# A change to a kernel

A Trainium2 kernel in raw Bass. Each change is traced through the code before it is run; then its result is given, and at the end why.

## The inputs

From the reference program:

~~~python
D_MODEL = 1024
BATCH = 1
SEQ = 256
DEPTH = 1
DEC_BATCH = 1
DEC_SEQ = 1024
PAST_LEN = 512
GRID_W = 64
D_MIX = D_MODEL
D_FOURIER = D_MIX // 2
N_FOURIER_GROUPS = 4
FOURIER_GROUP_W = D_FOURIER // N_FOURIER_GROUPS
D_RET = D_MIX - D_FOURIER
N_RET_HEADS = 4
HEAD_DIM = D_RET // N_RET_HEADS
CHUNK = 128
N_EXPERTS = 16
EC_CAPACITY_FACTOR = 2
D_EXPERT_FF = 2816
ROPE_BASE = 10000.0
EPS = 1e-6
D_IN_PROJ = D_FOURIER + 5 * D_RET
LOG_GAMMA_FWD = np.log(1.0 - 2.0 ** (-5.0 - np.arange(N_RET_HEADS))).astype(np.float32)
LOG_GAMMA_BWD = np.log(1.0 - 2.0 ** (-5.5 - np.arange(N_RET_HEADS))).astype(np.float32)
kernel_name = "hybrid_fnet_retention_ec_moe_diffusion_step"
_drawn_inputs = setup_inputs
def setup_inputs(seed: int = 0) -> dict:
    key = jax.random.key(seed)
    ks = jax.random.split(key, 20)
    f32 = jnp.float32
    nrm = lambda k, shape, s: jax.random.normal(k, shape, f32) * s
    return {
        "x_prompt": nrm(ks[0], (BATCH, SEQ, D_MODEL), 1.0),
        "x_sample": nrm(ks[1], (DEC_BATCH, DEC_SEQ, D_MODEL), 1.0),
        "state_ret": nrm(ks[2], (DEC_BATCH, DEPTH, 2, N_RET_HEADS, HEAD_DIM, HEAD_DIM), 0.5),
        "c": nrm(ks[3], (DEC_BATCH, D_MODEL), 1.0),
        "c_ctx": nrm(ks[4], (D_MODEL,), 1.0),
        "norm1_g": 1.0 + nrm(ks[5], (DEPTH, D_MODEL), 0.01),
        "norm2_g": 1.0 + nrm(ks[6], (DEPTH, D_MODEL), 0.01),
        "final_g": 1.0 + nrm(ks[7], (D_MODEL,), 0.01),
        "w_mod": nrm(ks[8], (DEPTH, D_MODEL, 6 * D_MODEL), D_MODEL ** -0.5),
        "b_mod": nrm(ks[9], (DEPTH, 6 * D_MODEL), 0.01),
        "w_in": nrm(ks[10], (DEPTH, D_MODEL, D_IN_PROJ), D_MODEL ** -0.5),
        "w_fmix": nrm(ks[11], (DEPTH, N_FOURIER_GROUPS, FOURIER_GROUP_W, FOURIER_GROUP_W), FOURIER_GROUP_W ** -0.5),
        "w_out": nrm(ks[12], (DEPTH, D_MIX, D_MODEL), D_MIX ** -0.5),
        "w_router": nrm(ks[13], (DEPTH, D_MODEL, N_EXPERTS), D_MODEL ** -0.5),
        "w_gate": nrm(ks[14], (DEPTH, N_EXPERTS, D_MODEL, D_EXPERT_FF), D_MODEL ** -0.5),
        "w_up": nrm(ks[15], (DEPTH, N_EXPERTS, D_MODEL, D_EXPERT_FF), D_MODEL ** -0.5),
        "w_down": nrm(ks[16], (DEPTH, N_EXPERTS, D_EXPERT_FF, D_MODEL), D_EXPERT_FF ** -0.5),
    }
def setup_inputs(seed=0):
    import zlib
    import numpy as np
    out = dict(_drawn_inputs(seed))
    spreads = {}
    factors = {'norm1_g': 4.282, 'norm2_g': 4.21, 'final_g': 5.737}
    for name, (base, spread) in spreads.items():
        noise = np.random.default_rng([zlib.crc32(name.encode()), seed]).standard_normal(out[name].shape)
        drawn = base * np.exp(spread * noise) if base else spread * noise
        out[name] = __import__('jax').numpy.asarray(drawn.astype(out[name].dtype))
    for name, factor in factors.items():
        out[name] = (out[name] * factor).astype(out[name].dtype)
    return out
~~~

## The kernel

This version passes the check below. Parts that the changes do not touch are left out, as marked.

~~~python
import numpy as np
import concourse.bass as bass
from concourse import mybir
from contextlib import ExitStack
F32 = mybir.dt.float32
F32R = mybir.dt.float32r
I32 = mybir.dt.int32
U32 = mybir.dt.uint32
ALU = mybir.AluOpType
ACT = mybir.ActivationFunctionType
AX = mybir.AxisListType
P = 128
D = 1024
NK = D // P
N_S, N_P = 1024, 256
N = N_S + N_P
TS, TP = N_S // P, N_P // P
T = TS + TP
H = 4
DIN = 3072
E = 16
FF = 2816
CS, CP = 2 * N_S // E, 2 * N_P // E
C = CS + CP
W_STEP = 256
STEPS = FF // W_STEP
# ... lines 27 to 64 left out
def build(nc, io, stop_after="G"):
    ctx = ExitStack()
    with ctx:
        def sem(name):
            sems.append(nc.alloc_semaphore(name=name))
            return sems[-1]
# ... lines 71 to 75 left out
        catT = io["catT"] if "catT" in io else nc.dram_tensor("catT", [D, N], F32).ap()
# ... lines 77 to 86 left out
        def waits(eng, *pairs):
            pairs = [(sm, v if isinstance(v, int) else eng.to_reg(v)) for sm, v in pairs]
            eng.wait_ge(a_const, 16)
            for sm, v in pairs:
                eng.wait_ge(sm, v)
# ... lines 92 to 95 left out
        with ExitStack() as c:
# ... lines 97 to 117 left out
            with nc.Block() as block:
# ... lines 119 to 183 left out
                def _(dve):
# ... lines 185 to 194 left out
                    for m in range(2):
                        gm = vecT[:, 48 + 8 * m:56 + 8 * m].unsqueeze(2).broadcast_to([P, NK, 2])
                        dve.scalar_tensor_tensor(scaleA[:, m, :, :], modT[:, 1 + 3 * m, :, :], 1.0, gm,
                                                 ALU.add, ALU.mult).then_inc(a_scale, 1)
                    dve.wait_ge(a_scale, 2)
                    for n, (k, g) in enumerate(groups):
# ... lines 201 to 205 left out
                        dve.tensor_scalar(hfull[:, n % 2, 0:b - a], tps[n % 3][:, 0:b - a],
                                          scaleA[:, 0, k, r:r + 1], modT[:, 0, k, r:r + 1],
                                          ALU.mult, ALU.add).then_inc(a_full, 1)
        with ExitStack() as c:
            NG = 4
# ... lines 211 to 255 left out
            nc.clear_and_free_semaphores([sm for sm in sems if sm.name.startswith("a_") and sm not in (a_const, *a_x)])
# ... lines 257 to 262 left out
            with nc.Block() as block:
                @block.sync
                def _(sp):
                    for dst, src in ((mask, "c_mask"), (qdec, "c_qdec"), (kdec, "c_kdec"), (sdec, "c_sdec")):
                        sp.dma_start(dst[:], io[src]).then_inc(b_tab, 16)
                    sp.dma_start(rope[:], io["c_rope"].rearrange("(t p) a c -> p t a c", p=P)).then_inc(b_tab, 16)
                    for sm in b_yout:
                        sp.sem_inc(sm, 16)
                    sp.sem_inc(b_finout, 32)
                    def row_tile(h, k, gates, use):
                        lo, hi = (4, 6) if gates else (1, 4)
                        sp.wait_ge(b_hi, use + 1)
                        sp.wait_ge(b_lo, use + 1)
                        dst = raw[:, k % NG, 0:P * (hi - lo)].rearrange("p (s c) -> p s c", c=P)
                        sp.dma_start(dst, w_in[k, :, lo:hi, bass.ds(h * P, P)]).then_inc(b_raw[k % NG], 16)
                    def first_states(h):
                        for d, at in ((0, 0), (1, TS - 1)):
                            src = state_in[0, 0, d, bass.ds(h, 1), :, :].rearrange("a p e -> p (a e)")
                            sp.dma_start(S[:, at, d, :], src).then_inc(b_s0, 16)
# ... lines 282 to 284 left out
                    def body(h, last):
                        for k in range(NK):
                            row_tile(h, k, True, NK + 2 * NK * h + k)
                        for g in range(T + 4):
                            if g < NK and not last:
                                row_tile(h + 1, g, False, 2 * NK * (h + 1) + g)
                            if g == 4:
                                sp.wait_ge(b_fin, h + 1)
                                for d in range(2):
                                    dst = state_out[0, 0, d, bass.ds(h, 1), :, :].rearrange("a p e -> p (a e)")
                                    sp.dma_start(dst, fin[:, d, :]).then_inc(b_finout, 16)
                            if g >= 4:
                                j = g - 4
                                t = ORDER[j]
                                waits(sp, (b_yc, 1 + T * h + j + 1))
                                dst = catT[bass.ds((H + h) * P, P), t * P:(t + 1) * P]
                                sp.dma_start(dst, yT[:, j % 2, :]).then_inc(b_yout[j % 2], 16)
# ... lines 302 to 305 left out
                    for sm in b_yout:
                        sp.wait_ge(sm, 16 + 16 * H * T // 2)
                    sp.wait_ge(b_finout, 32 + 32 * H)
                @block.tensor
                def _(pe):
                    pe.wait_ge(a_const, 16)
                    for sm, n in ((b_att, 2), (b_u, 2), (b_yt, 2)):
                        pe.sem_inc(sm, n)
# ... lines 314 to 382 left out
                def _(act):
                    for sm, n in ((b_hi, NG), (b_gate, 2), (b_trc, 1), (b_yc, 1)):
                        act.sem_inc(sm, n)
                    def split_hi(h, k, gates):
                        act.wait_ge(b_raw[k % NG], 16 * (4 * h + (2 if gates else 0) + k // NG + 1))
                        dst, cols = (wg[0], 256) if gates else (wq[0], 384)
                        act.activation(dst[:, k, :], raw[:, k % NG, 0:cols], ACT.Copy).then_inc(b_hi, 1)
# ... lines 390 to 392 left out
                    def body(h, last):
                        for s in range(T + 1):
                            if s < T:
                                act.wait_ge(b_proj, 2 * T * h + s + 1)
                                act.activation(p[:, s, :], proj[s % 2][:, 0:3 * P], ACT.Copy).then_inc(b_qkv, 1)
                                waits(act, (b_qkv, T * h + s + 1), (b_u, T * h + s + 1))
                                for d in range(2):
                                    op = act.activation(vdec[:, s % 2, d, :], p[:, s, 2 * P:3 * P], ACT.Copy,
                                                        scale=kdec[:, bass.ds(h, 1), d])
# ... lines 402 to 404 left out
                            if s >= 1:
# ... lines 406 to 409 left out
                                act.activation(qkT[:, t % 2, :, :].rearrange("p a c -> p (a c)"), tp[:, 0:2 * P],
                                               ACT.Copy).then_inc(b_trc, 1)
                        for g in range(T + 3):
# ... lines 413 to 419 left out
                            if g >= 3:
# ... lines 421 to 423 left out
                                act.activation(yT[:, j % 2, :], yps[:, 0:P], ACT.Copy).then_inc(b_yc, 1)
                    heads(act, body)
                @block.vector
                def _(dve):
                    for sm, n in ((b_lo, NG), (b_ud, 1), (b_atm, 1), (b_z, 2)):
                        dve.sem_inc(sm, n)
                    def split_lo(h, k, gates):
                        dve.wait_ge(b_hi, NG + 2 * NK * h + (NK if gates else 0) + k + 1)
# ... lines 432 to 437 left out
                    def body(h, last):
                        sd = [sdec[:, bass.ds(h, 1), d] for d in range(2)]
                        for s in range(T + 2):
# ... lines 441 to 450 left out
                            if 1 <= s <= T:
# ... lines 452 to 466 left out
                                if t == TS + 1:
                                    dve.scalar_tensor_tensor(fin[:, 0, :], S[:, t, 0, :], sd[0], uf, ALU.mult, ALU.add)
                                    dve.scalar_tensor_tensor(fin[:, 1, :], ub, sd[1], fin[:, 1, :],
                                                             ALU.mult, ALU.add).then_inc(b_fin, 1)
                                    op = dve.tensor_copy(S[:, t - 1, 1, :], ub)
                                op.then_inc(b_ud, 1)
                            if s >= 2:
# ... lines 474 to 476 left out
                                dve.tensor_tensor(AT[:, t, :, :], att[:, 0:P].unsqueeze(1).broadcast_to([P, 2, P]), m,
                                                  ALU.mult).then_inc(b_atm, 1)
                        dve.wait_ge(b_ud, 1 + T * h + T)
                        for n in range(TS - 1):
# ... lines 481 to 483 left out
                            dve.scalar_tensor_tensor(S[:, t - 1, 1, :], S[:, t, 1, :], sd[1], S[:, t - 1, 1, :],
                                                     ALU.mult, ALU.add).then_inc(b_sb, 1)
                        for j in range(T + 1):
                            if j < T:
# ... lines 488 to 491 left out
                                waits(dve, (b_st, T * h + j + 1))
# ... lines 493 to 508 left out
                def _(gp):
                    for sm, n in ((b_rope, 1), (b_qtd, 2), (b_zg, T), (b_y, 2)):
                        gp.sem_inc(sm, n)
                    gp.wait_ge(b_tab, 5 * 16)
                    def body(h, last):
                        for s in range(T + 1):
                            if s < TS:
# ... lines 516 to 520 left out
                                gp.tensor_tensor(out[:, :, 1, :], cs[:, :, 1, :], sn[:, :, 0, :],
                                                 ALU.add).then_inc(b_rope, 1)
                            if s >= 1:
                                t = s - 1
                                waits(gp, (b_trc, 1 + T * h + t + 1))
                                qd = qdec[:, bass.ds(h, 1), :, :].rearrange("p a d c -> p (a d) c")
                                gp.tensor_tensor(qTd[:, t, :, :], qkT[:, t % 2, 0, :].unsqueeze(1).broadcast_to([P, 2, P]),
                                                 qd, ALU.mult).then_inc(b_qtd, 1)
                        for j in range(T + 1):
                            if j < T:
                                waits(gp, (b_mv, T * h + j + 1))
                                gp.tensor_scalar(var[:, j % 2, :], mv[:, j % 2, :, 1], EPS, None, ALU.add).then_inc(b_var, 1)
                                gp.wait_ge(b_var, T * h + j + 1)
                                gp.tensor_tensor(rs[:, j % 2, :], var[:, j % 2, :], nhalf[:, 0:2], ALU.pow).then_inc(b_rs, 1)
                            if j >= 1:
# ... lines 536 to 539 left out
                                gp.tensor_tensor(zi, zi, p[:, ORDER[i], 0:2 * P], ALU.mult).then_inc(b_zg, 1)
                                gp.wait_ge(b_zg, T + T * h + i + 1)
                                gp.wait_ge(b_yt, T * h + i + 1)
                                gp.tensor_tensor(ysb[:, i % 2, :], z[:, i % 2, 0, :], z[:, i % 2, 1, :],
                                                 ALU.add).then_inc(b_y, 1)
                    heads(gp, body)
        with ExitStack() as c:
            NG = 4
# ... lines 548 to 574 left out
            with nc.Block() as block:
                @block.sync
                def _(sp):
                    sp.dma_start(chan[:], io["c_chan"]).then_inc(c_tab, 16)
                    sp.dma_start(wmix[:], io["w_fmix"][0].rearrange("g w v -> w g v")).then_inc(c_tab, 16)
                    sp.sem_inc(c_out, 16)
# ... lines 581 to 600 left out
                def _(pe):
# ... lines 602 to 611 left out
                    def mix(g):
                        m = M[:, bass.ds(g, 1), :, :].rearrange("p g a v -> p (g a) v")
                        pe.wait_ge(c_fold, g + 1)
                        for n in range(6):
# ... lines 616 to 624 left out
                            if n == 3:
                                waits(pe, (c_yd, g + 1), (c_ya, g + 1))
# ... lines 627 to 660 left out
                def _(act):
                    for sm, n in ((c_hi, NG), (c_ut, 3), (c_za, 1), (c_ya, 1)):
                        act.sem_inc(sm, n)
                    def split_hi(g):
                        for k in range(NK):
# ... lines 666 to 668 left out
                            act.activation(w[0][:, k, :], raw[:, k % NG, :], ACT.Copy).then_inc(c_hi, 1)
                    def take_u(g):
                        for q, (a, b) in enumerate(token_groups):
                            act.wait_ge(c_up, 3 * g + q + 1)
                            act.activation(UT[:, a:b], up[q][:, 0:b - a], ACT.Copy).then_inc(c_ut, 1)
                    def tiles(g):
                        for n in (0, 2, 4):
                            copy_z(act, lambda o, i: act.activation(o, i, ACT.Copy), g, n, c_za)
                            if n == 2:
                                act.wait_ge(c_row, g + 1)
                                act.activation(Zrow[:], pm[0:1, 384:512], ACT.Copy).then_inc(c_rowc, 1)
                    def finish(g):
                        act.wait_ge(c_pos, g + 1)
                        act.activation(Bs[:], pb[:], ACT.Copy).then_inc(c_bs, 1)
                        act.wait_ge(c_out, 16 * (g + 1))
                        act.activation(yf[:, 512:513], pm[:, 256:257], ACT.Copy)
                        act.activation(yf[:, N_S:N], pm[:, 0:N_P], ACT.Copy).then_inc(c_ya, 1)
                    split_hi(0)
                    for i in range(2):
                        act.wait_ge(c_m, 2 * i + 2)
                        act.activation(M[:, 2 * i:2 * i + 2, :, :].rearrange("p g a v -> p (g a v)"), zp[i][:],
                                       ACT.Copy).then_inc(c_mc, 1)
# ... lines 691 to 701 left out
                def _(dve):
                    for sm, n in ((c_lo, NG), (c_zd, 1), (c_yd, 1)):
                        dve.sem_inc(sm, n)
# ... lines 705 to 738 left out
        gates = [sb("gate1", [P, 2, D]), sb("gate2", [P, 2, D])]
        with ExitStack() as c:
# ... lines 741 to 780 left out
            with nc.Block() as block:
                @block.sync
                def _(sp):
                    for sm in d_st:
                        sp.sem_inc(sm, 32)
# ... lines 786 to 792 left out
                    def step(n, slot):
                        if inside(n, 0):
                            if not isinstance(n, int) or n >= 2:
                                sp.wait_ge(d_x1, n - 1)
                            if isinstance(n, int) and n >= TS:
                                src = io["x_prompt"][0, (n - TS) * P:(n - TS + 1) * P, :]
                            else:
                                src = io["x_sample"][0, bass.ds(n * P, P), :]
                            sp.dma_start(xt[:, slot, :], src).then_inc(d_x[slot], 16)
# ... lines 802 to 807 left out
                        if inside(n, -1):
                            sp.wait_ge(d_xn, n)
                            for dst, src in ((acc, x1), (xn2, xn)):
                                sp.dma_start(dst[bass.ds((n - 1) * P, P), :], src[:, 1 - slot, :]).then_inc(d_st[1 - slot], 16)
                    schedule(sp, step)
                    for sm in d_st:
                        sp.wait_ge(sm, 32 + 32 * T // 2)
                @block.tensor
                def _(pe):
                    pe.sem_inc(d_mm, 2)
                    pe.sem_inc(d_tr, 2)
                    pe.sem_inc(d_lg, 2)
# ... lines 820 to 829 left out
                    def step(n, slot):
                        if inside(n, 0):
                            pe.wait_ge(d_clo, 2 + n + 1)
                            pe.wait_ge(d_gx, n + 1)
                            for half in range(2):
                                for k in range(NK):
                                    for a, b in ((0, 0), (0, 1), (1, 0)):
                                        mm = pe.matmul(ops[slot][:, half * 512:(half + 1) * 512], ca[a][:, slot, k, :],
                                                       wo[b][:, k, half * 512:(half + 1) * 512],
                                                       start=(k == 0 and a == b), stop=(k == NK - 1 and a == 1))
                            mm.then_inc(d_mm, 1)
                        if inside(n, -2):
# ... lines 842 to 849 left out
                            for k in range(NK):
                                mm = pe.matmul(lg[:, 0:E], h2T[:, slot, k, :], wr[:, k, :], start=(k == 0), stop=(k == NK - 1))
# ... lines 852 to 854 left out
                def _(act):
                    for sm, n in ((d_chi, 2), (d_h2, 1), (d_lc, 1)):
                        act.sem_inc(sm, n)
                    for k in range(NK):
                        act.wait_ge(d_raw[k % NW], 16 * (k // NW + 1))
                        act.activation(wo[0][:, k, :], rawo[:, k % NW, :], ACT.Copy).then_inc(d_hi, 1)
                        if k % 2:
                            act.wait_ge(d_bc, NK * (k // 2 + 1))
                            act.activation(gates[k // 4][:, k // 2 % 2, :], ops[k // 2 % 2][:], ACT.Copy).then_inc(d_bcc, 1)
                    def split(m, slot):
                        act.wait_ge(d_cat[slot], 8 * (m - slot) + 16)
                        act.wait_ge(d_mm, m + 1)
                        act.activation(ca[0][:, slot, :, :], rawc[:, slot, :, :], ACT.Copy).then_inc(d_chi, 1)
                    split(0, 0)
                    def step(n, slot):
# ... lines 870 to 875 left out
                        if inside(n, -2):
# ... lines 877 to 879 left out
                            for k in range(NK):
                                op = act.activation(h2T[:, slot, k, :], trs[:, k * P:(k + 1) * P], ACT.Identity,
                                                    bias=modT[:, 3, k, r:r + 1], scale=scaleA[:, 1, k, r:r + 1])
                            op.then_inc(d_h2, 1)
                            waits(act, (d_lg, 2 + t + 1))
                            act.activation(L[:, bass.ds(t, 1), :], lg[:, 0:E].unsqueeze(1), ACT.Copy).then_inc(d_lc, 1)
                    schedule(act, step)
                @block.vector
                def _(dve):
                    dve.sem_inc(d_clo, 2)
                    dve.sem_inc(d_gx, 2)
                    dve.memset(ones[:], 1.0).then_inc(d_ones, 1)
                    for k in range(NK):
                        for n in range(4 * k, 4 * k + 4):
# ... lines 894 to 896 left out
                            dve.tensor_scalar(diag[:, n % 2, :], ident[:], modT[:, which, n % NK, r:r + 1], None,
                                              ALU.mult).then_inc(d_diag, 1)
# ... lines 899 to 907 left out
                    def step(n, slot):
                        if inside(n, 1):
                            split(n + 1, 1 - slot)
                        if inside(n, -1):
# ... lines 912 to 914 left out
                            dve.tensor_tensor(x1[:, at, :], ops[at][:], gates[0][:, r, :],
                                              ALU.mult).then_inc(d_gx, 1)
                            dve.wait_ge(d_rs, t + 1)
                            dve.tensor_scalar(xn[:, at, :], x1[:, at, :], rs[:, at, :], None, ALU.mult).then_inc(d_xn, 1)
                    schedule(dve, step)
                @block.gpsimd
                def _(gp):
                    def step(n, slot):
                        if inside(n, -1):
# ... lines 924 to 926 left out
                            gp.tensor_tensor(x1[:, at, :], x1[:, at, :], xt[:, at, :], ALU.add).then_inc(d_x1, 1)
                            waits(gp, (d_sq, t + 1))
                            gp.tensor_scalar(ss[:, at, :], ss[:, at, :], 1.0 / D, EPS, ALU.mult, ALU.add).then_inc(d_ms, 1)
# ... lines 930 to 934 left out
        with ExitStack() as c:
            mx = sb("mx", [P, T], F32, c)
            sm_ = sb("sm", [P, T], F32, c)
# ... lines 938 to 946 left out
            ROUNDS = CS // 8
            with nc.Block() as block:
# ... lines 949 to 962 left out
                def _(dve):
# ... lines 964 to 969 left out
                    own(dve.tensor_tensor(L[:], L[:], mx[:].unsqueeze(2).broadcast_to([P, T, E]), ALU.subtract))
                    own(dve.memset(affP[:], -1.0))
                    dve.wait_ge(e_exp, 1)
                    own(dve.tensor_reduce(sm_[:], L[:], AX.X, ALU.add))
                    own(dve.reciprocal(sm_[:], sm_[:]))
                    rcp = sm_[:].unsqueeze(2).broadcast_to([P, T, E])
                    dve.tensor_tensor(affP[:, :, 0:E], L[:, 0:TS, :], rcp[:, 0:TS, :], ALU.mult)
                    dve.tensor_tensor(affP[:, 0:TP, 32:48], L[:, TS:T, :], rcp[:, TS:T, :], ALU.mult).then_inc(e_aff, 1)
# ... lines 978 to 986 left out
                    dve.tensor_copy(vals[32:48, CP:2 * CP], vals[32:48, 0:CP]).then_inc(e_f, 1)
                    dve.tensor_scalar(idxf[32:48, :], idxf[32:48, :], float(N_S), None, ALU.add).then_inc(e_f, 1)
# ... lines 989 to 992 left out
                    @block.sync
                    def _(sp):
                        sp.wait_ge(e_t, 1)
                        sp.dma_start(io["vals"], vals[:]).then_inc(e_dbg, 16)
                        sp.dma_start(io["idx"], idxf[:]).then_inc(e_dbg, 16)
                        sp.dma_start(io["dbg"], L[:]).then_inc(e_dbg, 16)
                        sp.wait_ge(e_dbg, 48)
        if stop_after in "DE":
            return
        with ExitStack() as c:
            RING = 3
            G_, U_, D_ = 0, 1, 2
            raw = sb("rawW", [P, RING, 3, NK * W_STEP], F32, c)
            wGU = [[sb(f"w{n}_{x}", [P, NK, W_STEP], F32R, c) for x in ("hi", "lo")] for n in "GU"]
            wD = [sb(f"wD_{x}", [P, 2, 2, D], F32R, c) for x in ("hi", "lo")]
            X = sb("X", [P, NK, 2 * C], F32R, c)
            xm = sb("xm", [P, NK, C], F32, c)
            hid = sb("hid", [P, 2, 2, 2 * C], F32R, c)
            gl, ga, sg = sb("gl", [P, 2, C], F32, c), sb("ga", [P, 2, C], F32, c), sb("sg", [P, 2, C], F32, c)
            ul, ua, hf = sb("ul", [P, 2, C], F32, c), sb("ua", [P, 2, C], F32, c), sb("hf", [P, 2, C], F32, c)
            yp = sb("yp", [CP, D], F32, c)
            xg = [sb("xgS", [CS, D], F32, c), sb("xgP", [CP, D], F32, c)]
            ys = [sb("ysS", [CS, D], F32, c), sb("ysP", [CP, D], F32, c)]
            gi, si = sb("gi", [P, 2], I32, c), sb("si", [P, 2], I32, c)
            gc = sb("gc", [P, 2], F32, c)
            psG, psU = ps("psG", [P, 2, 512], c), ps("psU", [P, 2, 512], c)
            psS = ps("psS", [CS, 2, 512], c)
            psP = ps("psP", [2 * CP, 2, 512], c)
            XT = slice(2 * C, 3 * C)
            f_raw = [[sem(f"f_raw{n}{j}") for j in range(RING)] for n in "GUD"]
            f_hi, f_lo = [sem(f"f_hi{n}") for n in "GUD"], [sem(f"f_lo{n}") for n in "GUD"]
            f_g, f_u, f_d = sem("f_g"), sem("f_u"), sem("f_d")
            f_gl, f_ga, f_sg = sem("f_gl"), sem("f_ga"), sem("f_sg")
# ... lines 1026 to 1032 stand in the diff
            wg_ = io["w_gate"][0].rearrange("e (k p) f -> p e k f", p=P)
            wu_ = io["w_up"][0].rearrange("e (k p) f -> p e k f", p=P)
            wd_ = io["w_down"][0].rearrange("e (s f p) d -> p e s f d", p=P, f=2)
            pair = lambda t, e: t[:].rearrange("p (a e) -> p a e", e=E)[:, 0:3:2, bass.ds(e, 1)]
            def experts(eng, body):
                body(0, True, False)
                with eng.Fori(1, E - 1) as e:
                    body(e, False, False)
                body(E - 1, False, True)
            def raw_ready(eng, kind, e, i):
                eng.wait_ge(f_raw[kind][i % RING], 16 * (USES[i % RING] * e + i // RING + 1))
            def split_part(kind, i, half, part):
                a, b = half * NK * W_STEP // 2, (half + 1) * NK * W_STEP // 2
                if kind == D_:
                    dst = wD[part][:, i % 2, half, :]
                else:
                    dst = wGU[kind][part][:, half * NK // 2:(half + 1) * NK // 2, :].rearrange("p k f -> p (k f)")
                return dst, raw[:, i % RING, kind, a:b]
            def lo_half(eng, kind, e, i, half):
                eng.wait_ge(f_hi[kind], 2 * (STEPS * e + i) + half + 1)
                (hi, src), (lo, _) = split_part(kind, i, half, 0), split_part(kind, i, half, 1)
                eng.tensor_tensor(lo, src, hi.bitcast(F32), ALU.subtract).then_inc(f_lo[kind], 1)
            def following(e, i):
                return (e, i + 1) if i + 1 < STEPS else (e + 1, 0)
            with nc.Block() as block:
                @block.sync
                def _(sp):
                    def body(e, first, last):
                        for i in range(STEPS):
                            s = STEPS * e + i
                            for kind in (G_, U_, D_):
                                if not first or i >= RING:
                                    back = RING if i >= RING else STEPS + i - LAST[i]
                                    sp.wait_ge(f_lo[kind], 2 * (s - back + 1))
                                dst = raw[:, i % RING, kind, :]
                                if kind == D_:
                                    sp.dma_start(dst.rearrange("p (f d) -> p f d", f=2),
                                                 wd_[:, bass.ds(e, 1), i, :, :].rearrange("p e f d -> p (e f) d")
                                                 ).then_inc(f_raw[kind][i % RING], 16)
                                else:
                                    src = (wg_, wu_)[kind][:, bass.ds(e, 1), :, i * W_STEP:(i + 1) * W_STEP]
                                    sp.dma_start(dst.rearrange("p (k f) -> p k f", k=NK),
                                                 src.rearrange("p e k f -> p (e k) f")).then_inc(f_raw[kind][i % RING], 16)
                    experts(sp, body)
                @block.tensor
                def _(pe):
                    pe.sem_inc(f_d, 2)
                    def gate_or_up(kind, out, e, i):
                        s = STEPS * e + i
                        for k in range(NK):
                            if k in (0, NK // 2):
                                pe.wait_ge(f_lo[kind], 2 * s + (1 if k == 0 else 2))
                            for f in range(2):
                                hi, lo = (wGU[kind][x][:, k, f * P:(f + 1) * P] for x in range(2))
                                pe.matmul(out[:, f, 0:2 * C], hi, X[:, k, :], start=(k == 0), stop=False,
                                          skip_group_check=True)
                                mm = pe.matmul(out[:, f, 0:C], lo, X[:, k, 0:C], start=False, stop=(k == NK - 1),
                                               skip_group_check=True)
                        return mm
                    def down(e, i):
                        s = STEPS * e + i
# ... lines 1094 to 1100 stand in the diff
                                                                         h[:, CS:C], h[:, CS:C + CP])
                            for w, out, x in ((0, psS, latent_hi), (0, psS, latent_lo), (0, psP, context),
                                              (1, psS, latent_hi), (1, psP[0:CP], context_hi)):
                                for half in range(2):
                                    mm = pe.matmul(out[:, half, :], x, wD[w][:, i % 2, f, half * 512:(half + 1) * 512],
                                                   start=(i == 0 and f == 0 and w == 0 and x is not latent_lo),
                                                   stop=(i == STEPS - 1 and f == 1 and w == 1), skip_group_check=True)
                        mm.then_inc(f_d, 1)
                    def transpose_rows(k, bank):
                        out = psU[:, bank, XT]
                        pe.transpose(out[:, 0:CS], xg[0][:, k * P:(k + 1) * P], ident[:])
                        return pe.transpose(out[:, CS:C], xg[1][:, k * P:(k + 1) * P], ident[0:CP, 0:CP])
                    pe.wait_ge(f_got, 32)
                    for k in range(NK):
                        if k >= 2:
                            pe.wait_ge(f_xm, k - 1)
                        transpose_rows(k, k % 2).then_inc(f_xt, 1)
                    def body(e, first, last):
                        for i in range(STEPS):
                            s = STEPS * e + i
                            if i == 0:
                                pe.wait_ge(f_x, 2 * e + 2)
                            pe.wait_ge(f_ga, s + 1)
                            gate_or_up(G_, psG, e, i).then_inc(f_g, 1)
                            pe.wait_ge(f_ua, s + 1)
                            mm = gate_or_up(U_, psU, e, i)
                            if i >= STEPS - NK and not last:
                                if i == STEPS - NK:
                                    pe.wait_ge(f_got, 32 * (e + 2))
                                mm = transpose_rows(i - (STEPS - NK), 0)
                            mm.then_inc(f_u, 1)
                            if i:
                                down(e, i - 1)
                        down(e, STEPS - 1)
# ... lines 1135 to 1140 stand in the diff
                            dst, src = split_part(kind, i, half, 0)
                            act.activation(dst, src, ACT.Copy).then_inc(f_hi[kind], 1)
                    def x_hi(e):
                        act.wait_ge(f_xm, NK * (e + 1))
# ... lines 1145 to 1153 stand in the diff
                    def body(e, first, last):
                        for i in range(STEPS):
                            s, n = STEPS * e + i, following(e, i)
                            end = last and i == STEPS - 1
                            act.wait_ge(f_g, s + 1)
                            act.activation(gl[:], psG[:, :, C:2 * C], ACT.Copy).then_inc(f_gl, 1)
                            if not end:
# ... lines 1161 to 1181 stand in the diff
                        src = psU[:, bank, XT]
                        for r, a, b in ((0, 0, CS), (1, CS, C)):
                            op = dve.tensor_scalar(xm[:, k, a:b], src[:, a:b], scaleA[:, 1, k, r:r + 1],
                                                   modT[:, 3, k, r:r + 1], ALU.mult, ALU.add)
                        return op
                    def x_lo(e):
                        for half in range(2):
                            dve.wait_ge(f_xh, 2 * e + half + 1)
# ... lines 1190 to 1210 stand in the diff
                    for kind in (G_, U_):
                        for half in range(2):
                            lo_half(dve, kind, 0, 0, half)
                    x_lo(0)
                    def body(e, first, last):
                        for i in range(STEPS):
                            s, n = STEPS * e + i, following(e, i)
                            end = last and i == STEPS - 1
                            if i == 0 and not last:
                                dve.tensor_copy(gi[:].unsqueeze(2), pair(idxT, e + 1)).then_inc(f_gi, 1)
# ... lines 1221 to 1227 stand in the diff
                            dve.wait_ge(f_d, s + (1 if i else 2))
                            raw_ready(dve, D_, e, i)
                            for half in range(2):
                                dst, src = split_part(D_, i, half, 0)
                                dve.tensor_copy(dst, src).then_inc(f_hi[D_], 1)
                            dve.wait_ge(f_ul, s + 1)
                            if i >= STEPS - NK and not last:
                                x_mod(i - (STEPS - NK), 0).then_inc(f_xm, 1)
                            dve.tensor_tensor(ua[:], psU[:, :, 0:C], ul[:], ALU.add).then_inc(f_ua, 1)
                            dve.wait_ge(f_ua, 1 + s + 1)
# ... lines 1238 to 1255 stand in the diff
                    def gather(e):
                        waits(gp, (f_gi, e + 1))
                        for r, n in ((0, CS), (1, CP)):
# ... lines 1259 to 1265 stand in the diff
                    gather(0)
                    def body(e, first, last):
                        for i in range(STEPS):
                            if i == 0 and not last:
                                gp.wait_ge(f_xt, NK)
                                if not first:
                                    gp.wait_ge(f_u, STEPS * e)
                                gather(e + 1)
                            for half in range(2):
                                lo_half(gp, D_, e, i, half)
                            if i == 0 and not first:
                                scatter(e)
                            if i == 2 and not first:
                                gp.wait_ge(f_sc, 32 * e)
                                gp.sem_inc(f_free, 1)
                    experts(gp, body)
                    scatter(E)
                    gp.wait_ge(f_sc, 32 * E)
        with ExitStack() as c:
            xf = sb("xf", [P, T, D], F32, c)
            gf = sb("gf", [P, D], F32, c)
            sq = sb("sqG", [P, 2, D], F32, c)
            ss, rs = sb("ssG", [P, T], F32, c), sb("rsG", [P, T], F32, c)
            g_g, g_x = sem("g_g"), a_x
            g_sq, g_ms, g_rs, g_y, g_out = sem("g_sq"), sem("g_ms"), sem("g_rs"), sem("g_y"), sem("g_out")
            with nc.Block() as block:
                @block.sync
                def _(sp):
                    for t in range(T):
                        sp.dma_start(xf[:, t, :], acc[t * P:(t + 1) * P, :]).then_inc(g_x[t], 16)
                        if t == 0:
                            sp.dma_start(gf[:], io["final_g"].rearrange("(a d) -> a d", a=1).broadcast_to([P, D])
                                         ).then_inc(g_g, 16)
                    for t in range(T):
                        sp.wait_ge(g_y, t + 1)
                        dst = (io["y_sample"][0, t * P:(t + 1) * P, :] if t < TS else
                               io["y_prompt"][0, (t - TS) * P:(t - TS + 1) * P, :])
                        sp.dma_start(dst, xf[:, t, :]).then_inc(g_out, 16)
# ... lines 1304 to 1312 left out
                def _(gp):
                    for t in range(T):
                        gp.wait_ge(g_sq, t + 1)
                        gp.tensor_scalar(ss[:, t:t + 1], ss[:, t:t + 1], 1.0 / D, EPS, ALU.mult, ALU.add).then_inc(g_ms, 1)
# ... lines 1317 to 1319 left out
                def _(dve):
                    dve.wait_ge(g_g, 16)
                    for t in range(T):
                        dve.wait_ge(g_rs, t + 1)
                        dve.scalar_tensor_tensor(xf[:, t, :], xf[:, t, :], rs[:, t:t + 1], gf[:], ALU.mult,
                                                 ALU.mult).then_inc(g_y, 1)
_OUT = [("y_prompt", (1, N_P, D)), ("y_sample", (1, N_S, D)), ("state_out", (1, 1, 2, H, P, P))]
def kernel(x_prompt, x_sample, state_ret, c, c_ctx, norm1_g, norm2_g, final_g, w_mod, b_mod,
# ... lines 1328 to 1335 left out
    io = {k[3:]: nc.dram_tensor(k, v.shape, mybir.dt.from_np(v.dtype), kind="ExternalInput").ap() for k, v in arrays.items()}
    for k, shape in _OUT:
        io[k] = nc.dram_tensor(k, shape, F32, kind="ExternalOutput").ap()
# ... lines 1339 to 1342 left out
~~~

## The check

Each version is built for the chip and then run in the instruction-level simulator with its race detector on. The run must end, and the outputs must be finite and agree with the reference within bounds. A version can fail by a data race, a semaphore race, a deadlock, NaN or inf, wrong values, a read of memory that it has not written, or a refusal by the build. The simulator fills memory that was never written with NaN and refuses most reads of bytes that still belong to an earlier tile.

## Change 1, to the kernel above

~~~diff
--- before.py
+++ after.py
@@ -1026,7 +1026,7 @@
             f_ul, f_ua, f_hf = sem("f_ul"), sem("f_ua"), sem("f_hf")
             f_hh, f_hl = sem("f_hh"), sem("f_hl")
             f_gi, f_si, f_got, f_xt, f_xm = sem("f_gi"), sem("f_si"), sem("f_got"), sem("f_xt"), sem("f_xm")
-            f_xh, f_x, f_yp, f_ys, f_sc = sem("f_xh"), sem("f_x"), sem("f_yp"), sem("f_ys"), sem("f_sc")
+            f_xh, f_x, f_y, f_ys, f_sc = sem("f_xh"), sem("f_x"), sem("f_y"), sem("f_ys"), sem("f_sc")
             f_sum, f_free = sem("f_sum"), sem("f_free")
             USES = [len(range(j, STEPS, RING)) for j in range(RING)]
             LAST = [max(range(j, STEPS, RING)) for j in range(RING)]
@@ -1094,7 +1094,7 @@
                         pe.wait_ge(f_lo[D_], 2 * s + 2)
                         pe.wait_ge(f_hl, 1 + s + 1)
                         if i == 0:
-                            pe.wait_ge(f_ys, e + 1)
+                            pe.wait_ge(f_y, e + 1)
                         for f in range(2):
                             h = hid[:, i % 2, f, :]
                             latent_hi, latent_lo, context_hi, context = (h[:, 0:CS], h[:, C + CP:2 * C],
@@ -1135,6 +1135,7 @@
                     experts(pe, body)
                 @block.scalar
                 def _(act):
+                    act.sem_inc(f_y, 1)
                     def hi(kind, e, i):
                         raw_ready(act, kind, e, i)
                         for half in range(2):
@@ -1145,9 +1146,13 @@
                         for half in range(2):
                             a, b = half * NK // 2, (half + 1) * NK // 2
                             act.activation(X[:, a:b, 0:C], xm[:, a:b, :], ACT.Copy).then_inc(f_xh, 1)
-                    def take_low(e):
+                    def take_y(e):
                         act.wait_ge(f_d, 2 + STEPS * e)
-                        act.activation(yp[:].rearrange("p (a d) -> p a d", a=2), psP[CP:2 * CP, :, :], ACT.Copy).then_inc(f_yp, 1)
+                        act.wait_ge(f_si, e)
+                        for dst, src, scale in ((ys[0], psS[:], gc[:, 0:1]), (ys[1], psP[0:CP], 1.0),
+                                                (yp, psP[CP:2 * CP], 1.0)):
+                            op = act.activation(dst[:].rearrange("p (a d) -> p a d", a=2), src, ACT.Copy, scale=scale)
+                        op.then_inc(f_y, 1)
                     hi(G_, 0, 0)
                     hi(U_, 0, 0)
                     x_hi(0)
@@ -1161,21 +1166,21 @@
                                 hi(G_, *n)
                             act.wait_ge(f_ga, 1 + s + 1)
                             act.activation(sg[:], ga[:], ACT.Silu).then_inc(f_sg, 1)
-                            if i == 0 and not first:
-                                take_low(e)
                             act.wait_ge(f_u, s + 1)
                             act.activation(ul[:], psU[:, :, C:2 * C], ACT.Copy).then_inc(f_ul, 1)
                             if not end:
                                 hi(U_, *n)
+                            if i == 0 and not first:
+                                take_y(e)
+                            act.wait_ge(f_hf, s + 1)
+                            act.activation(hid[:, i % 2, :, 0:C], hf[:], ACT.Copy).then_inc(f_hh, 1)
                             if i == STEPS - 1 and not last:
                                 x_hi(e + 1)
-                            act.wait_ge(f_hf, s + 1)
-                            act.activation(hid[:, i % 2, :, 0:C], hf[:], ACT.Copy).then_inc(f_hh, 1)
                     experts(act, body)
-                    take_low(E)
+                    take_y(E)
                 @block.vector
                 def _(dve):
-                    for sm in (f_ga, f_ua, f_hl, f_ys):
+                    for sm in (f_ga, f_ua, f_hl):
                         dve.sem_inc(sm, 1)
                     dve.tensor_copy(gi[:].unsqueeze(2), pair(idxT, 0)).then_inc(f_gi, 1)
                     def x_mod(k, bank):
@@ -1190,21 +1195,10 @@
                             a, b = half * NK // 2, (half + 1) * NK // 2
                             dve.tensor_tensor(X[:, a:b, C:2 * C], xm[:, a:b, :], X[:, a:b, 0:C].bitcast(F32),
                                               ALU.subtract).then_inc(f_x, 1)
-                    def take_y(e):
+                    def for_scatter(e):
                         dve.wait_ge(f_free, e)
                         dve.tensor_copy(si[:].unsqueeze(2), pair(idxT, e - 1))
                         dve.tensor_copy(gc[:].unsqueeze(2), pair(gT, e - 1)).then_inc(f_si, 1)
-                        dve.wait_ge(f_si, e)
-                        dve.wait_ge(f_d, 2 + STEPS * e)
-                        g2 = [gates[1][0:n, r, :].rearrange("p (a d) -> p a d", a=2) for r, n in ((0, CS), (1, CP))]
-                        dve.scalar_tensor_tensor(ys[0][:].rearrange("p (a d) -> p a d", a=2), psS[:], gc[:, 0:1], g2[0],
-                                                 ALU.mult, ALU.mult)
-                        dve.wait_ge(f_yp, e)
-                        yp_ = yp[:].rearrange("p (a d) -> p a d", a=2)
-                        dve.tensor_tensor(yp_, psP[0:CP, :, :], yp_, ALU.add).then_inc(f_sum, 1)
-                        dve.wait_ge(f_sum, e)
-                        dve.scalar_tensor_tensor(ys[1][:].rearrange("p (a d) -> p a d", a=2), yp_, gc[0:CP, 1:2], g2[1],
-                                                 ALU.mult, ALU.mult).then_inc(f_ys, 1)
                     for k in range(NK):
                         dve.wait_ge(f_xt, k + 1)
                         x_mod(k, k % 2).then_inc(f_xm, 1)
@@ -1221,7 +1215,7 @@
                             dve.wait_ge(f_gl, s + 1)
                             dve.tensor_tensor(ga[:], psG[:, :, 0:C], gl[:], ALU.add).then_inc(f_ga, 1)
                             if i == 0 and not first:
-                                take_y(e)
+                                for_scatter(e)
                             for half in range(2):
                                 if not end:
                                     lo_half(dve, G_, *n, half)
@@ -1238,18 +1232,19 @@
                             dve.wait_ge(f_sg, s + 1)
                             dve.wait_ge(f_hl, s + 1)
                             dve.tensor_tensor(hf[:], sg[:], ua[:], ALU.mult).then_inc(f_hf, 1)
-                            for half in range(2):
-                                if not end:
-                                    lo_half(dve, U_, *n, half)
-                            if i == STEPS - 1 and not last:
-                                x_lo(e + 1)
+                            if not end:
+                                lo_half(dve, U_, *n, 0)
                             dve.wait_ge(f_hh, s + 1)
                             for dst, a, b in ((C, CS, C), (C + CP, 0, CS)):
                                 op = dve.tensor_tensor(hid[:, i % 2, :, dst:dst + b - a], hf[:, :, a:b],
                                                        hid[:, i % 2, :, a:b].bitcast(F32), ALU.subtract)
                             op.then_inc(f_hl, 1)
+                            if not end:
+                                lo_half(dve, U_, *n, 1)
+                            if i == STEPS - 1 and not last:
+                                x_lo(e + 1)
                     experts(dve, body)
-                    take_y(E)
+                    for_scatter(E)
                 @block.gpsimd
                 def _(gp):
                     gp.sem_inc(f_free, 1)
@@ -1259,7 +1254,13 @@
                             gp.indirect_dma_start(xg[r][:], None, xn2[:], bass.IndirectOffsetOnAxis(ap=gi[0:n, r:r + 1], axis=0)
                                                   ).then_inc(f_got, 16)
                     def scatter(e):
-                        waits(gp, (f_ys, 1 + e))
+                        gp.wait_ge(f_y, 1 + e)
+                        gp.tensor_tensor(ys[1][:], ys[1][:], yp[:], ALU.add).then_inc(f_sum, 1)
+                        gp.tensor_tensor(ys[0][:], ys[0][:], gates[1][:, 0, :], ALU.mult)
+                        gp.wait_ge(f_sum, e)
+                        gp.scalar_tensor_tensor(ys[1][:], ys[1][:], gc[0:CP, 1:2], gates[1][0:CP, 1, :],
+                                                ALU.mult, ALU.mult).then_inc(f_ys, 1)
+                        waits(gp, (f_ys, e))
                         for r, n in ((0, CS), (1, CP)):
                             gp.indirect_dma_start(acc[:], bass.IndirectOffsetOnAxis(ap=si[0:n, r:r + 1], axis=0), ys[r][:], None,
                                                   compute_op=ALU.add).then_inc(f_sc, 16)
~~~

### Trace

1. The diff, hunk by hunk.
 - Semaphores: `f_yp` becomes `f_y`; `f_ys`, `f_sum` and `f_free` stay.
 - PE: `down(e, 0)` waits `f_y >= e+1` in place of `f_ys`.
 - ACT start: `act.sem_inc(f_y, 1)`.
 - ACT: `take_low` becomes `take_y`, which drains `psS` to `ys[0]` (scaled by `gc[:, 0:1]`), `psP[0:CP]` to `ys[1]` and `psP[CP:2*CP]` to `yp`.
 - ACT body: `take_y` moves after `hi(U_, *n)`; `x_hi(e+1)` moves after the `f_hh` copy.
 - DVE: `f_ys` loses its initial 1; `take_y` shrinks to `for_scatter`, writing `si` and `gc`.
 - DVE body: the second U low half and `x_lo` move after `f_hl`.
 - Pool `scatter`: adds `yp`, multiplies by the gates, scales by `gc`, then scatters.

2. Shapes, with CS = 128, CP = 32, C = 160. `psS[:]` is [128, 2, 512] and `ys[0]` viewed as `p (a d)` is [128, 2, 512]. `psP[0:CP]` and `psP[CP:2*CP]` are [32, 2, 512], and `ys[1]` and `yp` are [32, 1024]. `gc[:, 0:1]` has 128 rows, matching `psS`. The Trainium skill gives ACTIVATE as func(scale·in + bias) with a [P,1] scale, and ACT may read PSUM as fp32. The partition 32 to 0 move for `yp` already stood in `take_low`. Shapes agree.

3. Pool operands. `ys`, `yp`, `gates[1]` and `gc` are all created with `sb`, so no Pool operand lies in PSUM, which GpSimd cannot reach. `gates[1][:, 0, :]` is [128, 1024] against `ys[0]`; `gates[1][0:CP, 1, :]` is [32, 1024]. Is `scalar_tensor_tensor` legal on Pool? The Trainium skill does not say, and no other printed Pool line uses it. The printed lines show no conflict, but some risk stays open.

4. Arithmetic. Before, the latent result was psS·gc·gate; now ACT forms psS·gc and Pool multiplies by the gate. For context, before: (psP low rows + yp)·gc[.,1]·gate; now `ys[1] + yp`, then `ALU.mult, ALU.mult` with `gc[0:CP, 1:2]` and gate row 1. The same products in the same order; only the engine differs.

5. Counts of `f_y`. The initial value is 1. `take_y(e)` runs for e = 1 to 15 in the bodies and for 16 at the end, each adding 1. PE at e = 0 needs 1; at e = 1 needs 2, after `take_y(1)`; at e = 15 needs 16, after `take_y(15)`. Pool `scatter(16)` needs 17, which `take_y(E)` gives. Only ACT increments it, in order.

6. Counts of `f_sum` and `f_ys`. Both begin at 0 now and are raised once per scatter. `scatter(1)` waits 1 and 1; `scatter(16)` waits 16 and 16. Since `f_ys` was removed from DVE's initial list, `(f_ys, e)` is the right target: with a leftover 1 it would pass early. The list now reads `(f_ga, f_ua, f_hl)`, which settles it.

7. Could ACT overwrite `ys` while the previous scatter DMA reads it? `take_y(2)` waits `f_si >= 2`. DVE gives that after `f_free >= 2`. Pool raises `f_free` to 2 in body 1, i = 2, after `gp.wait_ge(f_sc, 32 * e)` with 32, both DMAs of `scatter(1)`. For e = 16, `f_free` reaches 16 in body 15 after `f_sc` 480. `ys`, `yp`, `si` and `gc` are therefore all released first. Conversely, Pool reads `gc` and `si` after `f_y`, which ACT raises only after `act.wait_ge(f_si, e)`. The chain is complete.

8. `ys[0]` is multiplied on Pool with no increment of its own. Does `f_ys` cover it? The Trainium skill warns that consecutive Pool instructions are no barrier between cores, but each core takes its queue in order and an instruction completes only when all eight cores signal. So the later 32-partition instruction signals after every core has left the `ys[0]` multiply. `f_ys` was previously used the same way, on DVE. The dependent pair on `ys[1]` carries `gp.wait_ge(f_sum, e)` besides.

9. PSUM. Formerly DVE read `psS` and `psP`, and ACT read `psP`. Now one engine, ACT, drains all four banks after `f_d >= 2 + 11e`, when `down(e-1, 10)` has finished. PE writes them next in `down(e, 0)`, after `f_y >= e+1`. ScalarE is a strict FIFO, so the increment on the third copy follows the other two. No bank conflict appears.

10. Deadlock at body 1, i = 0, s = 11. ACT: `f_g` 12, `gl`, hi G, `f_ga`, `sg`, `f_u` 12, `ul`, hi U, then `f_d` 13 and `f_si` 1. DVE raises `f_si` just after `ga`, needing `f_free` 1, the initial value. `f_d` 13 needs `f_hl` 12 from body 0's last trip and the D low halves that Pool made at that trip; neither waits on body 1's `take_y`. DVE meanwhile goes through lo G, D high parts with `f_d >= s+2` = 13, `f_ul`, `ua`, `hf`. ACT then copies `hid`. PE's `down(1, 0)` comes after U at i = 1, and needs DVE's D high, Pool's D low (before `scatter(1)`) and `f_y` 2. No cycle.

11. DVE reorder, middle trip s = 5. `lo_half(U_, *n, 0)` needs `f_hi[U]` 13, and ACT issues `hi(U_, *n)` before waiting on `f_hf`. `f_hh` 6 follows `hf`. After `f_hl`, half 1 needs 14, issued with the first. PE's next U matmuls wait for 2s+1 and 2s+2 in half order, still the order of increments. Writing U low is safe because hi U already followed `f_u`.

12. Last trip, i = 10. `x_hi(e+1)` waits `f_xm` 8(e+2); `x_mod` runs at i = 3 to 10, its eighth before `ua`, so it is met. Writing X follows ACT's `f_u` wait, so PE has finished with expert e's X. DVE's `x_lo` comes last, after `f_xh`, and `hh` does not depend on it. PE starts the next expert only at `f_x` 2e+4. In the final body both are skipped, and `end` suppresses both U halves.

13. End: ACT `take_y(E)` needs `f_d` 178 and `f_si` 16; PE's 176 downs plus 2 give 178, and `for_scatter(E)` needs `f_free` 16. `scatter(E)` makes `f_sc` 512, which the last line awaits.

14. Weighing. The riskiest new access is ACT overwriting `ys` and `yp` against the in-flight scatter; `act.wait_ge(f_si, e)` through `f_free` and `f_sc` closes it. The remaining doubt is the Pool `scalar_tensor_tensor` at build. The forecast is a pass.

Verdict before the run: it passes the check (chance of passing: 84 in 100).

### Result

The version was refused by the build.

~~~text
ValueError: I-11361: Engine Pool is invalid for TensorScalarPtr instruction. Must be DVE. A scalar_tensor_tensor runs only on the Vector engine (DVE), and the compiler refuses the program. Use nc.vector.scalar_tensor_tensor
  line 1282, in _: experts(gp, body)
  line 1040, in experts: body(e, False, False)
  line 1278, in body: scatter(e)
  line 1261, in scatter: gp.scalar_tensor_tensor(ys[1][:], ys[1][:], gc[0:CP, 1:2], gates[1][0:CP, 1, :],
~~~

## Trying a fix

Step 3 left this fault open: its doubt about `scalar_tensor_tensor` on Pool is what I-11361 reports, at line 1261 in `scatter`, reached from `experts(gp, body)`. The product has to become Pool `tensor_tensor` calls, ordered by counts of their own; no other printed Pool line has this slip.

~~~diff
--- before.py
+++ after.py
@@ -1257,8 +1257,9 @@
                         gp.wait_ge(f_y, 1 + e)
                         gp.tensor_tensor(ys[1][:], ys[1][:], yp[:], ALU.add).then_inc(f_sum, 1)
-                        gp.tensor_tensor(ys[0][:], ys[0][:], gates[1][:, 0, :], ALU.mult)
-                        gp.wait_ge(f_sum, e)
-                        gp.scalar_tensor_tensor(ys[1][:], ys[1][:], gc[0:CP, 1:2], gates[1][0:CP, 1, :],
-                                                ALU.mult, ALU.mult).then_inc(f_ys, 1)
+                        gp.tensor_tensor(ys[0][:], ys[0][:], gates[1][:, 0, :], ALU.mult).then_inc(f_sum, 1)
+                        gp.wait_ge(f_sum, 3 * e - 1)
+                        gp.tensor_tensor(ys[1][:], ys[1][:], gc[0:CP, 1:2].broadcast_to([CP, D]), ALU.mult).then_inc(f_sum, 1)
+                        gp.wait_ge(f_sum, 3 * e)
+                        gp.tensor_tensor(ys[1][:], ys[1][:], gates[1][0:CP, 1, :], ALU.mult).then_inc(f_ys, 1)
                         waits(gp, (f_ys, e))
                         for r, n in ((0, CS), (1, CP)):
~~~

Pool already runs `tensor_tensor` with a broadcast operand in this kernel. `scatter(e)` starts with `f_sum` at 3(e-1); the add and the `ys[0]` product raise it to 3e-1, the `gc` product to 3e, so each reader of `ys[1]` waits for its writer and `ys[0]` is covered too. `f_ys` still counts e. The new risks are the [32, 1] to [32, 1024] broadcast and any fault in the rest of the change that the refusal hid. Both look small. Chance of passing: 86 in 100.

The patched version passed the check.

The run confirms that the build accepts the broadcast `tensor_tensor`, and that the check passes without a race, deadlock or wrong values; the patched version was not run on a chip. The patch cures the fault and keeps the drain on ACT and the gating on Pool. The try says that the product "has to become" Pool `tensor_tensor` calls, which is too strict: by the message, `scalar_tensor_tensor` could also have gone back to DVE with waits to match. It adds slight extra order: waiting for `3 * e - 1` holds the `gc` product behind the `ys[0]` product too.

## Why change 1 failed

The rule that decides the case comes from the message: the Vector engine alone takes this instruction. Before the change, DVE's `take_y` issued the same form for the context rows, as `dve.scalar_tensor_tensor(ys[1][:]..., yp_, gc[0:CP, 1:2], g2[1], ...)`, and that placement protected it. The refusal comes while the program is built, so no order of events or count of semaphores bears on it.

The trace in hindsight. Step 3 asked the right question, whether `scalar_tensor_tensor` is legal on Pool, and left it at "some risk stays open"; step 14 then forecast a pass with the question unanswered. That SBUF operands and matching shapes suit Pool does not show that Pool accepts the instruction.

The printed code gave a sign. Before the change, each printed `scalar_tensor_tensor` is on `dve`: for `scaleA`, `fin`, `S`, the old `ys`, and the final `xf`. The printed Pool compute lines use only `tensor_tensor` and `tensor_scalar`. That is evidence rather than proof, but step 3 noted only the Pool half of it and gave it little weight.

The counts in steps 5, 7 and 13 hold: `f_y` 17, `f_d` 178, `f_sc` 512. The `f_sum` counts of step 6 belong to the refused version; in the patched version `f_sum` rises three times per scatter, so `scatter(16)` waits for 47 and 48.

To carry over. When a change moves an arithmetic step from the Vector engine to Pool, check that Pool accepts each instruction by name, apart from its operands' memory and shapes; `scalar_tensor_tensor` is refused there, while two `tensor_tensor` products, the first with a broadcast operand, were accepted here.
